# A change to a kernel

A Trainium2 kernel in Tile for eight cores. Each change is traced through the code before it is run; then its result is given, and at the end why.

## The inputs

From the reference program:

~~~python
D_MODEL = 1024
BATCH = 1
SEQ = 256
DEPTH = 2
GRID_W = 64
CTX_LEN = 256
HEAD_DIM = 64
D_MIX = D_MODEL
CONV_CH = D_MIX // 4
NA_HEADS = (3 * D_MIX // 8) // HEAD_DIM
NA_DIM = NA_HEADS * HEAD_DIM
SW_HEADS = (D_MIX - CONV_CH - NA_DIM) // HEAD_DIM
SW_KV_HEADS = 2
SW_DIM = SW_HEADS * HEAD_DIM
SW_KV_DIM = SW_KV_HEADS * HEAD_DIM
CONV_WIDTH = 3
NA_WIN_R = 8
NA_WIN_C = 16
NA_QB = 16
NA_KB = NA_QB + NA_WIN_C
SW_RADIUS = 128
SW_BLOCK = 128
ROPE_THETA = 10000.0
D_FF = 2816
N_EXPERTS = 8
TOP_K = 2
D_FF_EXPERT = 3584
N_DENSE = (DEPTH + 1) // 2
N_MOE = DEPTH // 2
EPS = 1e-6
NEG_INF = -1e30
Q_SPLITS = [CONV_CH, 2 * CONV_CH, 3 * CONV_CH, 3 * CONV_CH + NA_DIM]
KV_OFF = 3 * CONV_CH + NA_DIM + SW_DIM
KV_SPLITS = [NA_DIM, 2 * NA_DIM, 2 * NA_DIM + SW_KV_DIM]
KV_WIDTH = 2 * NA_DIM + 2 * SW_KV_DIM
D_IN = KV_OFF + KV_WIDTH
kernel_name = "hybrid_ctxprefix_conv_natten_swa_moe"
_drawn_inputs = setup_float32
def setup_float32(seed: int = 0) -> dict:
    key = jax.random.key(0)
    ks = iter(jax.random.split(key, 24))
    def nrm(shape, scale):
        return jax.random.normal(next(ks), shape, jnp.float32) * scale
    return {
        'x': nrm((BATCH, SEQ, D_MODEL), 1.0),
        'c': nrm((BATCH, D_MODEL), 1.0),
        'ctx': nrm((BATCH, CTX_LEN, D_MODEL), 1.0),
        'c_ctx': nrm((D_MODEL,), 1.0),
        'w_ada': nrm((DEPTH, D_MODEL, 6 * D_MODEL), 0.5 * D_MODEL ** -0.5),
        'b_ada': nrm((DEPTH, 6 * D_MODEL), 0.02),
        'g_norm1': 1.0 + nrm((DEPTH, D_MODEL), 0.02),
        'g_norm2': 1.0 + nrm((DEPTH, D_MODEL), 0.02),
        'w_in': nrm((DEPTH, D_MODEL, D_IN), D_MODEL ** -0.5),
        'conv_w': nrm((DEPTH, CONV_WIDTH, CONV_CH), CONV_WIDTH ** -0.5),
        'na_rpb': nrm((DEPTH, NA_HEADS, 2 * NA_WIN_R - 1, 2 * NA_WIN_C - 1), 0.1),
        'sw_sink': nrm((DEPTH, SW_HEADS), 0.5),
        'g_mix': 1.0 + nrm((DEPTH, D_MIX), 0.02),
        'w_out': nrm((DEPTH, D_MIX, D_MODEL), D_MIX ** -0.5),
        'ffn_w_gate': nrm((N_DENSE, D_MODEL, D_FF), D_MODEL ** -0.5),
        'ffn_w_up': nrm((N_DENSE, D_MODEL, D_FF), D_MODEL ** -0.5),
        'ffn_w_down': nrm((N_DENSE, D_FF, D_MODEL), D_FF ** -0.5),
        'w_router': nrm((N_MOE, D_MODEL, N_EXPERTS), D_MODEL ** -0.5),
        'moe_w_gate': nrm((N_MOE, N_EXPERTS, D_MODEL, D_FF_EXPERT), D_MODEL ** -0.5),
        'moe_w_up': nrm((N_MOE, N_EXPERTS, D_MODEL, D_FF_EXPERT), D_MODEL ** -0.5),
        'moe_w_down': nrm((N_MOE, N_EXPERTS, D_FF_EXPERT, D_MODEL), D_FF_EXPERT ** -0.5),
        'g_final': 1.0 + nrm((D_MODEL,), 0.02),
    }
def setup_float32(seed=0):
    import zlib
    import numpy as np
    out = dict(_drawn_inputs(seed))
    spreads = {}
    factors = {'g_norm1': 3.727,
     'g_norm2': 3.225,
     'na_rpb': 8.0,
     'sw_sink': 8.0,
     'g_mix': 4.162,
     'g_final': 2.737}
    for name, (base, spread) in spreads.items():
        noise = np.random.default_rng([zlib.crc32(name.encode()), seed]).standard_normal(out[name].shape)
        drawn = base * np.exp(spread * noise) if base else spread * noise
        out[name] = __import__('jax').numpy.asarray(drawn.astype(out[name].dtype))
    for name, factor in factors.items():
        out[name] = (out[name] * factor).astype(out[name].dtype)
    return out
def setup_inputs():
    return {k: jnp.asarray(v).astype(jnp.bfloat16) for k, v in setup_float32(0).items()}
~~~

## The kernel

This version passes the check below. Parts that the changes do not touch are left out, as marked.

~~~python
import numpy as np
import ml_dtypes
import concourse.bass as bass
from concourse import mybir
from contextlib import ExitStack
BF = mybir.dt.bfloat16
F16 = mybir.dt.float16
F32 = mybir.dt.float32
I16 = mybir.dt.int16
I32 = mybir.dt.int32
U32 = mybir.dt.uint32
ALU = mybir.AluOpType
# ... lines 13 to 17 left out
EPS = 1e-6
# ... lines 19 to 76 left out
def kernel(tc, ins, outs):
    nc = tc.nc
    V, S, G, T, Q = nc.vector, nc.scalar, nc.gpsimd, nc.tensor, nc.sync
# ... lines 80 to 84 left out
    with ExitStack() as es:
        cp = es.enter_context(tc.sbuf_pool(name="const", bufs=1))
        wk = es.enter_context(tc.sbuf_pool(name="work", bufs=2))
        NW = 11
# ... lines 89 to 119 left out
                    break
            chunks.append((dma, size))
            return dma
        ccb = cp.tile([128, 2], BF, name="ccb")
        wada = {}
# ... lines 125 to 131 stand in the diff
        Q.dma_start(out=xt[0][:], in_=ins["x"][0].rearrange("(t p) f -> p t f", p=128))
        pk = cp.tile([128, 512], BF, name="pk")
        Q.dma_start(out=pk[:], in_=d_pk[:, :])
        identb, rev, tri, rot = (pk[:, 128 * i:128 * i + 128] for i in range(4))
        rows1 = cp.tile([96, 128], BF, name="rows1")
        S.dma_start(out=rows1[:], in_=ins["b_ada"].rearrange("l (b c) -> (l b) c", c=128))
        rows2 = cp.tile([40, 128], BF, name="rows2")
        S.dma_start(out=rows2[0:16, :], in_=ins["g_norm1"].rearrange("l (b c) -> (l b) c", c=128))
        S.dma_start(out=rows2[16:32, :], in_=ins["g_norm2"].rearrange("l (b c) -> (l b) c", c=128))
# ... lines 141 to 154 stand in the diff
        V.memset(wcv[64:128], 0.0)
        mxad = wk.tile([128, 3648], I16, name="mxad", tag="mxad", bufs=1)
        adadst = mxad[:, 2112:3648].bitcast(F32)
        rcv_all = wk.tile([128, 2, 8, 256], F16, name="rcv_all", tag="rcv", bufs=1)
        ffn_tmp = wk.tile([128, 2304], F32, name="ffn_tmp", tag="ffn_tmp", bufs=1)
        NT = 3
        wd3 = [cp.tile([128, 1024], BF, name=f"wd3{i}") for i in range(NT)]
        bias_pad = [la_tile(512, BF) for _ in range(3)]
# ... lines 163 to 165 left out
        for st in range(2):
            V.memset(ucv[st][:], 0.0)
        wbank = ps("w", 1)
        def dummy(n):
            for _ in range(n):
# ... lines 171 to 176 left out
        s1 = (1 - s).with_bounds(min_val=0, max_val=1)
        cex = cp.tile([128, 2], F32, name="cex")
        S.activation(cex[:], ccb[:], ACT.Exp, scale=-1.0)
        V.tensor_scalar_add(cex[:], cex[:], 1.0)
        V.reciprocal(cex[:], cex[:])
        cact = cp.tile([128, 2], F16, name="cact")
        V.tensor_tensor(out=cact[:], in0=cex[:], in1=ccb[:], op=ALU.mult)
# ... lines 184 to 186 left out
        def load_rpb(l, eng, after=None):
            for u, (h, blk) in enumerate(((hA, s), (hA, s1), (hB, s))):
# ... lines 189 to 192 left out
                v = flat[bass.ds(off, 1)]
                for j in range(2):
                    ap = bass.AP(tensor=v.tensor, offset=v.offset + 31 * j - 48, ap=[[1, 64], [31, 4], [1, 64]])
# ... lines 196 to 201 left out
        def load_win(l):
            w = win[l] = big([128, 8, 480], BF, f"win{l}")
            src = ins["w_in"][l].rearrange("(k p) c -> p k c", p=128)
            def ld(lo, n, off, mx):
                off = off.with_bounds(min_val=0, max_val=mx)
                if l:
                    bulk(w[:, :, lo:lo + n], src[:, :, bass.ds(off, n)], 4 * 128 * 8 * n)
                else:
                    Q.dma_start(out=w[:, :, lo:lo + n], in_=src[:, :, bass.ds(off, n)])
# ... lines 211 to 225 left out
        xt[1] = big([128, 2, 1024], BF, "xt1")
        w0 = load_win(0)
        next(w0)
        Q.dma_start(out=xt[1][:], in_=ins["ctx"][0].rearrange("(t p) f -> p t f", p=128))
        next(w0)
        Q.dma_start(out=tab, in_=d_tab[bass.ds(a, 1)].rearrange("o p c -> p (o c)"))
        Q.dma_start(out=mask2[:], in_=d_mask[bass.ds((a * 2 + s).with_bounds(min_val=0, max_val=3), 1)].rearrange("o p (u t) -> p (o u) t", u=2))
        next(w0)
        n_coll = [0]
        def gather(dst, src, rearrange=False):
            n_coll[0] += 1
            with tc.high_priority(), tc.collective(replica_groups=RG, shared_outs=[dst], sems=1, stream=f"s{n_coll[0]}") as cc:
                (r,) = cc.sems
                if rearrange:
                    inc = cc.remote_dma_broadcast_einops(dst, src, remote_sem=r, rearrange="R p S f -> S p R f")
                else:
                    inc = cc.remote_dma_broadcast_einops(dst, src, remote_sem=r, repeat="R p f -> S p R f")
# ... lines 243 to 246 left out
        def ada_mm(pt, lo, i0, i1, wsrc):
            for i in range(i0, i1):
                w_, o_ = wsrc(lo + i)
                T.matmul(pt[:, 2 * i:2 * i + 2], lhsT=w_[:, o_:o_ + 128], rhs=cact[:], start=True, stop=True)
# ... lines 251 to 256 left out
        def ada_recv(l, lo, hi, dst):
            n = hi - lo
            red = wk.tile([128, n, 2], F32, name="adared", tag="adared", bufs=1)
            V.tensor_reduce(red[:].rearrange("p n t -> p (n t)"), dst.rearrange("p r c -> p c r"), axis=AX.X, op=ALU.add)
            V.tensor_tensor(out=ada[l][:, lo:hi, :], in0=red[:],
                            in1=badaT[:, 48 * l + lo:48 * l + hi].unsqueeze(2).to_broadcast([128, n, 2]), op=ALU.add)
# ... lines 263 to 267 left out
        load_rpb(0, G, hold["adasrc"])
# ... lines 269 to 273 left out
        for l in range(2):
            G.dma_start(out=cwb[:, l, :], in_=ins["conv_w"][l, :, bass.ds(pid * 32, 32)].rearrange("w c -> c w"))
        for i, h in ((0, hA), (1, hB)):
            G.dma_start(out=sinkb[:, i, :], in_=ins["sw_sink"][:, bass.ds((h - a * 6).with_bounds(min_val=0, max_val=5), 1)].rearrange("l o -> o l").partition_broadcast(128))
        for i, h in ((0, hA), (1, hB)):
            G.dma_start(out=gmb[64 * i:64 * i + 64, :], in_=ins["g_mix"][:, bass.ds((256 + h * 64).with_bounds(min_val=256, max_val=960), 64)].rearrange("l c -> c l"))
        G.dma_start(out=gmc[:], in_=ins["g_mix"][:, bass.ds(pid * 32, 32)].rearrange("l c -> c l"))
        G.dma_start(out=wrt[:], in_=ins["w_router"][0].rearrange("(k p) e -> p k e", p=128))
# ... lines 282 to 285 left out
        G.tensor_copy(cwf[:], cwb[:])
        G.tensor_scalar(nsink[:], in0=sinkb[:], scalar1=fsk, scalar2=osk, op0=ALU.mult, op1=ALU.add)
        G.tensor_scalar_mul(nsink[:], nsink[:], -1.0)
        dcw = cp.tile([32, 2, 3, 32], BF, name="dcw")
        for l in range(2):
            for w in range(3):
                G.tensor_scalar(dcw[:, l, w, :], in0=identb[0:32, 0:32], scalar1=cwf[:, l, w:w + 1], scalar2=None, op0=ALU.mult)
        G.tensor_copy(gm[:], gmb[:])
        G.tensor_copy(gmcf[:], gmc[:])
        ident = cp.tile([128, 128], F16, name="ident")
        identf = cp.tile([128, 128], F32, name="identf")
        ssx = cp.tile([128, 2, 2], F32, name="ssx")
        junk = la_tile(1024, BF)
        junk2 = la_tile(1024, BF)
        yy = {}
# ... lines 301 to 318 stand in the diff
            for t in range(2):
                V.scalar_tensor_tensor(d[:, t, 1, :], in0=ident[:], scalar=r[:, t:t + 1], in1=d[:, t, 0, :], op0=ALU.mult, op1=ALU.subtract)
            return d
        def transposes(st, d):
            xTp[st] = [mm() for _ in range(4)]
            for k in range(8):
                for t in range(2):
                    for h in range(2):
                        T.matmul(xTp[st][k // 2][:, (k % 2) * 256 + t * 128:(k % 2) * 256 + t * 128 + 128], lhsT=xt[st][:, t, k * 128:(k + 1) * 128], rhs=d[:, t, h, :], start=h == 0, stop=h == 1)
        def modulate_first(st, on_act=(1, 3, 5, 7)):
            yi = wk.tile([128, 8, 260], I16, name="yfirst", tag=f"yall{st}", bufs=1)
            y = yi[:].bitcast(F16)
            for k in range(8):
                src = xTp[st][k // 2][:, (k % 2) * 256:(k % 2) * 256 + 256]
                if k in on_act:
                    S.activation(y[:, k, 0:256], src, ACT.Identity, scale=aall[:, k, st:st + 1], bias=ada[0][:, k, st:st + 1])
                else:
                    V.tensor_scalar(y[:, k, 0:256], in0=src, scalar1=aall[:, k, st:st + 1], scalar2=ada[0][:, k, st:st + 1], op0=ALU.mult, op1=ALU.add)
            yy[st] = y
        def own_residual(st):
            pt = pst()
            for t in range(2):
                T.matmul(pt[:, t * 128:(t + 1) * 128], lhsT=xt[st][:, t, bass.ds(pid * 128, 128)], rhs=identb, start=True, stop=True)
            V.tensor_copy(xres[st][:], pt[:, 0:256])
# ... lines 343 to 345 left out
        bc = {}
        def split(r, n, nm):
            hl = wk.tile([128, 2, n], BF, name="hl" + nm, tag=f"hl{n}", bufs=2)
            V.tensor_copy(hl[:, 0, :], r)
            V.tensor_tensor(out=hl[:, 1, :], in0=r, in1=hl[:, 0, :], op=ALU.subtract)
            return hl
        def bcast(hl, cols, pt):
            for i, c in enumerate(cols):
                for h in range(2):
                    T.matmul(pt[:, i * 128:(i + 1) * 128], lhsT=hl[:, h, c:c + 1].to_broadcast([128, 128]), rhs=identb, start=h == 0, stop=h == 1)
# ... lines 356 to 365 stand in the diff
            pt = pst()
            bcast(hl, (0, 1), pt)
            Rb[st] = wk.tile([128, 256], F32, name="Rb", tag=f"Rb{st}", bufs=1)
            S.copy(Rb[st][:], pt[:, 0:256])
        def set_shift(l, j):
            t = shc[l, j] = cp.tile([128, 8, 2], F16, name=f"shc{l}{j}")
            V.tensor_copy(t[:], ada[l][:, 8 * j:8 * j + 8, :])
        def shift_cols(l, j, parts, name):
            pt = pst()
            for i, (w, c0, M) in enumerate(parts):
                for k in range(8):
                    T.matmul(pt[0:M, 2 * i:2 * i + 2], lhsT=w[:, k, c0:c0 + M], rhs=shc[l, j][:, k, :], start=k == 0, stop=k == 7)
            t = cp.tile([128, len(parts), 2], F32, name=name)
            for i0, i1 in ((i, j_) for i, j_ in spans([M for _, _, M in parts])):
                M = parts[i0][2]
                V.tensor_copy(t[0:M, i0:i1, :], pt[0:M, 2 * i0:2 * i1].rearrange("p (i t) -> p i t", t=2))
# ... lines 382 to 390 left out
        bias = {}
        for u in range(3):
            bias[0, u] = bias[1, u] = bias_pad[u]
        def make_bias(l):
            for u, half in ((0, 0), (1, 1), (2, 0)):
                pt = pst()
                T.matmul(pt[:, 0:256], lhsT=rev, rhs=rpf[l, u][:].rearrange("p r c -> p (r c)"), start=True, stop=True)
                V.scalar_tensor_tensor(bias[l, u][:, 0:256], in0=pt[:, 0:256], scalar=f8, in1=mask2[:, half, :], op0=ALU.mult, op1=ALU.add)
# ... lines 399 to 403 left out
        def proj(l, st, c0, M):
            pt = mm()
            for k in range(8):
                T.matmul(pt[0:M, 0:256], lhsT=win[l][:, k, c0:c0 + M], rhs=yy[st][:, k, 0:256], start=k == 0, stop=k == 7)
# ... lines 408 to 414 left out
        def put_v(l, st, pv):
            if l == 0:
                S.copy(vv[l][:, 2 * st:2 * st + 2, :], pv[:, 0:256].rearrange("p (t c) -> p t c", t=2))
            else:
                for t in range(2):
                    V.scalar_tensor_tensor(vv[l][:, 2 * st + t, :], in0=pv[:, t * 128:(t + 1) * 128], scalar=rcol[st][:, t:t + 1], in1=bc["v"][:, st, :], op0=ALU.mult, op1=ALU.add)
        def rope_in(l, pt):
# ... lines 422 to 424 left out
            else:
                V.tensor_tensor(out=q16[:], in0=pt[:, 0:256], in1=Rb[0][:], op=ALU.mult)
# ... lines 427 to 431 left out
        def rope_sum(q16, pr, outs_, cols=None):
            t1 = wk.tile([128, 256], F32, name="rt1", tag="rt1", bufs=1)
            t2 = wk.tile([128, 256], F32, name="rt2", tag="rt2", bufs=1)
            if cols is None:
                V.tensor_tensor(out=t1[:], in0=q16[:], in1=cos, op=ALU.mult)
                V.tensor_tensor(out=t2[:], in0=pr[:, 0:256], in1=sin, op=ALU.mult)
            else:
                V.scalar_tensor_tensor(t1[:], in0=q16[:], scalar=cols[0], in1=cos, op0=ALU.add, op1=ALU.mult)
                V.scalar_tensor_tensor(t2[:], in0=pr[:, 0:256], scalar=cols[1], in1=sin, op0=ALU.add, op1=ALU.mult)
            for dst, sl in outs_:
                V.tensor_tensor(out=dst, in0=t1[:, sl], in1=t2[:, sl], op=ALU.add)
        def q_tile(st):
            return wk.tile([128, 256], F16, name="qo", tag=f"qo{st}", bufs=1)
        def q_outs(qo):
            return [(qo[:, i * 128:(i + 1) * 128], bass.ds((blk * 128).with_bounds(min_val=0, max_val=128), 128)) for i, blk in ((0, s), (1, s1))]
        def conv_in(l, st, pc):
# ... lines 448 to 451 left out
            if l:
                h = wk.tile([32, 256], F32, name="cvh", tag="cvy1", bufs=1)
                S.copy(h[:], pc[0:32, 0:256])
                for t_, i in ((e[:, 0, :], 2), (h[:], 0), (e[:, 1, :], 1)):
                    G.tensor_tensor(out=t_, in0=t_, in1=Rb[st][0:32, :], op=ALU.mult)
                    G.tensor_scalar(t_, in0=t_, scalar1=bc["c"][:, i, st:st + 1], scalar2=None, op0=ALU.add)
                G.tensor_tensor(out=u[:, 1:257], in0=h[:], in1=e[:, 0, :], op=ALU.mult)
            else:
                V.tensor_tensor(out=u[:, 1:257], in0=pc[0:32, 0:256], in1=e[:, 0, :], op=ALU.mult)
            return pc, u, e
        def conv_taps(l, st, pc, u, e):
            for w in range(3):
                T.matmul(pc[0:32, 256:512], lhsT=dcw[:, l, w, :], rhs=u[:, w:w + 256], start=w == 0, stop=w == 2)
            y = wk.tile([32, 256], F32, name="cvy", tag=f"cvy{st}", bufs=1)
            V.tensor_tensor(out=y[:], in0=pc[0:32, 256:512], in1=e[:, 1, :], op=ALU.mult)
            return y
        def conv_pay(l, y, pay):
            for hh in range(2):
# ... lines 470 to 478 stand in the diff
                V.tensor_copy(spt[u][:, 512:513], nsink[:, u // 2, l:l + 1])
        def mixer(l, st, qo, conv, fill):
            nk = 4 if st == 0 else 2
            W = nk * 128
            k0 = 0 if st == 0 else 256
# ... lines 484 to 486 left out
            po = pss()
# ... lines 488 to 493 left out
            def soft(u):
                negm = wk.tile([128, 1], F32, name="negm", tag="negm", bufs=4)
                V.tensor_tensor_reduce(out=spt[u][:, c0:512], in0=pS[u][:, 0:W], in1=bias[l, u] if st == 0 else zb[:, 0:256],
                                       scale=-0.125, scalar=nsink[:, u // 2, l:l + 1], op0=ALU.add, op1=ALU.min, accum_out=negm[:])
                P[u] = wk.tile([128, 516], F16, name="P", tag="P", bufs=3)
                rs[u] = wk.tile([128, 1], F32, name="rs", tag="rs", bufs=4)
                S.activation(P[u][:, 0:W + 1], spt[u][:, c0:513], ACT.Exp, bias=negm[:], scale=-1.0, accum_out=rs[u][:])
            def diag(u):
                ri = wk.tile([128, 1], F32, name="ri", tag="ri", bufs=4)
                V.reciprocal(ri[:], rs[u][:])
# ... lines 504 to 511 left out
            def values(u):
                out_ = po2 if u == 2 else po
# ... lines 514 to 527 left out
            values(0)
            diag(2)
            y = conv_taps(l, st, *conv())
            turn(2)
            values(1)
# ... lines 533 to 546 stand in the diff
            p32 = payi[:, 256:264].bitcast(F32)
            V.tensor_copy(p32[:, 2:4], psm[:, 2:4])
            V.tensor_copy(p32[:, bass.ds(s1, 1)], psm[:, 1:2])
            V.tensor_copy(p32[:, bass.ds(s, 1)], psm[:, 0:1])
            if st:
                mx = mxad[:, 0:2112].rearrange("p (r c) -> p r c", r=8)
            else:
                mx = wk.tile([128, 8, 264], I16, name="mx", tag="mx0", bufs=1)[:]
            gather(mx, payi[:])
            return mx
        def load_wout(l):
            w = wout[l]
# ... lines 559 to 568 left out
        def own_cols():
            V.tensor_copy(gcol[:], colsT[:].rearrange("p (g k) -> p g k", k=8)[:, :, bass.ds(pid, 1)].rearrange("p g o -> p (g o)"))
        def own_ada(l, j0, j1):
            V.tensor_copy(adao[l][:, j0:j1, :],
                          ada[l][:].rearrange("p (j f) t -> p j f t", j=6)[:, j0:j1, bass.ds(pid, 1), :].rearrange("p j o t -> p j (o t)"))
        def a_own(l, j, gi, name):
            t = cp.tile([128, 2], F32, name=name)
            V.tensor_scalar(t[:], in0=adao[l][:, j, :], scalar1=1.0, scalar2=gcol[:, gi:gi + 1], op0=ALU.add, op1=ALU.mult)
            return t
        def outproj(l, st, mx):
            w = wout[l]
            sv = mx[:, :, 256:264].bitcast(F32)
# ... lines 581 to 587 stand in the diff
            res = []
            pc = mm()
            for half in range(2):
                for rr in range(8):
                    T.matmul(pc[:, half * 128:half * 128 + 128], lhsT=wcv[64:128, rr, half, :], rhs=m16[64:128, rr, 128:256], start=rr == 0, stop=rr == 7)
            res.append(pc[:, 0:256])
            both = mm()
            R = wk.tile([128, 768], F32, name="R", tag="R", bufs=1)
            p1 = pst()
            bcast(hl, range(4), p1)
            S.copy(R[:, 0:512], p1[:])
            for g in range(2):
                po = both[:, 256 * g:256 * g + 256]
                for blk in range(2):
                    for i in range(4):
# ... lines 603 to 605 left out
                        T.matmul(po[:, blk * 128:blk * 128 + 128], lhsT=w[0:K, rr, :], rhs=m16[0:K, rr, cs], start=i == 0, stop=i == 3)
                res.append(po)
                if g == 0:
                    p2 = pst()
                    bcast(hl, range(4, 6), p2)
                    S.copy(R[:, 512:768], p2[:, 0:256])
# ... lines 612 to 615 left out
            for i in range(3):
                V.tensor_tensor(out=m_[i], in0=res[i], in1=R[:, 256 * i:256 * i + 256], op=ALU.mult)
            V.tensor_tensor(out=m_[0], in0=m_[0], in1=m_[1], op=ALU.add)
            V.scalar_tensor_tensor(xres[st][:], in0=m_[2], scalar=g1, in1=xres[st][:], op0=ALU.mult, op1=ALU.add)
            V.scalar_tensor_tensor(xres[st][:], in0=m_[0], scalar=g1, in1=xres[st][:], op0=ALU.mult, op1=ALU.add)
            yield
        def send_norm(st, acol):
# ... lines 623 to 629 stand in the diff
                T.matmul(pt[:, t:t + 1], lhsT=sq[:, t * 128:(t + 1) * 128], rhs=onesb[:], start=True, stop=True)
            V.tensor_copy(yi[:, 256:260].bitcast(F32), pt[:, 0:2])
            yai = wk.tile([128, 8, 260], I16, name="yall", tag=f"yall{st}", bufs=1)
            gather(yai[:], yi[:])
            yy[st] = yai[:].bitcast(F16)
            return yai
        fw = {}
        def load_ffn():
            fw["g"] = big([128, 8, 352], BF, "fg")
            fw["u"] = big([128, 8, 352], BF, "fu")
            fw["d"] = big([128, 3, 1024], BF, "fd")
            for nm, key in (("g", "ffn_w_gate"), ("u", "ffn_w_up")):
                for h in range(4):
                    bulk(fw[nm][:, 2 * h:2 * h + 2, :], ins[key][0].rearrange("(k p) f -> p k f", p=128)[:, 2 * h:2 * h + 2, :])
# ... lines 644 to 647 left out
        class Ffn:
# ... lines 649 to 651 left out
            def gate_up(self, m):
                st = self.st
                M = 128 if m < 2 else 96
                ig, iu = (m, 2 + m) if m < 2 else (4, 5)
                pg, pu = mm(), mm()
                for pt, w in ((pg, fw["g"]), (pu, fw["u"])):
                    for k in range(8):
                        T.matmul(pt[0:M, 0:256], lhsT=w[:, k, m * 128:m * 128 + M], rhs=yy[st][:, k, 0:256], start=k == 0, stop=k == 7)
                if m == 0:
                    norm_rows(st, self.hl)
                yield
                R = Rb[st]
# ... lines 664 to 676 stand in the diff
                snd = wk.tile([128, 8, 256], F16, name="snd", tag=f"snd{st}", bufs=1)
                for f2 in range(4):
                    pd = mm()
                    for ff in range(2):
                        f = 2 * f2 + ff
                        for m in range(3):
                            M = 128 if m < 2 else 96
                            T.matmul(pd[:, ff * 256:ff * 256 + 256], lhsT=fw["d"][0:M, m, f * 128:(f + 1) * 128], rhs=self.act[0:M, m, :], start=m == 0, stop=m == 2)
# ... lines 685 to 692 left out
            def reduce(self):
# ... lines 694 to 697 left out
                V.scalar_tensor_tensor(xres[st][:], in0=pa[:, 0:256], scalar=adao[0][:, 5, st:st + 1], in1=xres[st][:], op0=ALU.mult, op1=ALU.add)
# ... lines 699 to 706 left out
        extra = {NW: "rcv", NW + 1: "ffn_tmp", NW + 2: "mxad", NW + 3: "wo_all"}
        NP = NW + len(extra)
        def piece_tile(q, shape, name):
            if q in extra:
                return wk.tile(shape, BF, name=name, tag=extra[q], bufs=1)
            return big(shape, BF, name)
        def load_piece(q):
            e, j = divmod(q, 3)
            if j < 2:
                gu = piece_tile(q, [128, 4, 896], f"gu{j}")
                for c0, nm in ((0, "moe_w_gate"), (448, "moe_w_up")):
                    src = ins[nm][0, e].rearrange("(k p) f -> p k f", p=128)
# ... lines 719 to 732 left out
        def small(shape, nm, dt=F32):
            return wk.tile(shape, dt, name=nm, tag=nm, bufs=1)
        class Route:
            pass
        route = Route()
        def route_consts():
# ... lines 739 to 741 left out
            V.tensor_scalar_mul(da[:, 128:136], wrt[:, bass.ds(pid, 1), :].rearrange("p o e -> p (o e)"), a21)
            route.da = da
# ... lines 744 to 749 left out
            route.shr = shr
            w32 = small([128, 8, 8], "wr32")
            V.tensor_copy(w32[:], wrt[:])
            pt = pst()
            for k in range(8):
                T.matmul(pt[:, 0:8], lhsT=ada[1][:, 24 + k, 0:1].to_broadcast([128, 128]), rhs=w32[:, k, :], start=k == 0, stop=k == 7)
            route.sw = cp.tile([128, 8], F32, name="swr")
            V.tensor_copy(route.sw[:], pt[:, 0:8])
            dgf = cp.tile([128, 128], F32, name="dgf")
            V.tensor_scalar_mul(dgf[:], identf[:], gcol[:, 4:5])
            route.dgf = dgf
        def send_tok(diag, extra, nm):
            w = 1 + extra
# ... lines 763 to 769 stand in the diff
            for t in range(2):
                T.matmul(pts[t][:, 128 + extra:129 + extra], lhsT=sq[:, t * 128:(t + 1) * 128], rhs=onesb[:], start=True, stop=True)
            for t in range(2):
                if t:
                    S.copy(y[:, t * 128:(t + 1) * 128], pts[t][:, 0:128])
                else:
                    V.tensor_copy(y[:, t * 128:(t + 1) * 128], pts[t][:, 0:128])
                V.tensor_copy(pi[:, 256 + 2 * w * t:256 + 2 * w * (t + 1)].bitcast(F32), pts[t][:, 128:128 + w])
            ya = wk.tile([128, 8, 256 + 4 * w], I16, name="tall" + nm, tag="yall0", bufs=1)
# ... lines 779 to 785 stand in the diff
            ohs[e] = wk.tile([128, 2, 256], BF, name="oh", tag="P", bufs=3)
            for t in range(2):
                V.tensor_scalar(ohs[e][:, t, :], in0=iota1, scalar1=route.lp[:, t, e:e + 1], scalar2=None, op0=ALU.is_equal)
        def receive_tokens():
            ya, st, R = route.ya, route.st, route.R
            lb = route.lb = wk.tile([128, 10240], I16, name="lb", tag="la", bufs=1)
            G.memset(lb[:], 0)
            L = small([128, 2, 8], "L")
            v8 = small([128, 2, 8], "v8")
            ix = small([128, 2, 8], "ix", U32)
            V.tensor_tensor(out=L[:], in0=st[:, :, 0:8], in1=R[:].unsqueeze(2).to_broadcast([128, 2, 8]), op=ALU.mult)
            V.tensor_tensor(out=L[:], in0=L[:], in1=route.sw[:].unsqueeze(1).to_broadcast([128, 2, 8]), op=ALU.add)
# ... lines 798 to 800 left out
            d21 = small([128, 2], "d21")
            V.tensor_tensor(out=d21[:], in0=v8[:, :, 1], in1=v8[:, :, 0], op=ALU.subtract)
            ixf = small([128, 2, 2], "ixf")
            V.tensor_copy(ixf[:], ix[:, :, 0:2])
            e1, e2 = small([128, 2, 8], "e1"), small([128, 2, 8], "e2")
            l1, l2 = small([128, 2, 8], "l1"), small([128, 2, 8], "l2")
            sl = small([128, 2, 16], "sl", BF)
            ib = [ixf[:, :, j:j + 1].to_broadcast([128, 2, 8]) for j in range(2)]
            V.tensor_tensor(out=e1[:], in0=iota8, in1=ib[0], op=ALU.is_equal)
            V.tensor_tensor(out=e2[:], in0=iota8, in1=ib[1], op=ALU.is_equal)
            V.tensor_tensor(out=sl[:, :, 0:8], in0=e1[:], in1=e2[:], op=ALU.add)
            V.tensor_tensor(out=l1[:], in0=iota8, in1=ib[0], op=ALU.is_gt)
            V.tensor_tensor(out=l2[:], in0=iota8, in1=ib[1], op=ALU.is_gt)
            V.tensor_tensor(out=sl[:, :, 8:16], in0=l1[:], in1=l2[:], op=ALU.add)
# ... lines 815 to 820 left out
            cnt = small([1, 16], "cnt", I32)
            V.tensor_scalar(cnt[0:1, 0:8], in0=pq[0:1, 0:8], scalar1=1.0, scalar2=None, op0=ALU.max)
            V.tensor_copy(cnt[0:1, 8:16], pq[0:1, 8:16])
            lp = small([128, 2, 8], "lp")
            V.scalar_tensor_tensor(lp[:].rearrange("p t e -> p (t e)"), in0=pq[:, 16:32], scalar=1.0,
                                   in1=sl[:, :, 0:8], op0=ALU.add, op1=ALU.mult)
            base = small([128, 8], "bs")
            V.tensor_copy(base[:], pq[:, 8:16])
            route.cnt, route.lp, route.base, route.e1, route.e2 = cnt, lp, base, e1, e2
            one_hot(0)
            h2f = lb[:, 6144:8192].bitcast(F16).rearrange("p (t r c) -> p t r c", t=2, r=8)
            h2t = wk.tile([128, 2, 8, 128], BF, name="h2t", tag="snd0", bufs=1)
            for t in range(2):
                S.activation(h2f[:, t], ya[:, :, t * 128:(t + 1) * 128], ACT.Copy, scale=R[:, t:t + 1])
# ... lines 835 to 848 stand in the diff
            V.scalar_tensor_tensor(ap_[:], in0=route.lp[:], scalar=-1.0, in1=route.base[:].unsqueeze(1).to_broadcast([128, 2, 8]), op0=ALU.add, op1=ALU.add)
            sj = small([128, 2, 2], "sj")
            for j, e_ in ((0, route.e1), (1, route.e2)):
                m_ = small([128, 2, 8], f"sjm{j}")
                V.tensor_tensor(out=m_[:], in0=ap_[:], in1=e_[:], op=ALU.mult)
                V.tensor_reduce(sj[:, j, :], m_[:], axis=AX.X, op=ALU.add)
            route.sg = wk.tile([128, 4, 256], F16, name="sg", tag="mx0", bufs=1)
            route.gt = [wk.tile([128, 512], F16, name="gtm", tag="PT", bufs=2) for _ in range(2)]
            gu_ = wk.tile([128, 512], F16, name="gtu", tag="R", bufs=1)
            for t, gt in enumerate(route.gt):
                G.tensor_scalar(gt[:], in0=iota0, scalar1=sj[:, 0, t:t + 1], scalar2=g[:, 0, t:t + 1], op0=ALU.is_equal, op1=ALU.mult)
                G.tensor_scalar(gu_[:], in0=iota0, scalar1=sj[:, 1, t:t + 1], scalar2=g[:, 1, t:t + 1], op0=ALU.is_equal, op1=ALU.mult)
                G.tensor_tensor(out=gt[:], in0=gt[:], in1=gu_[:], op=ALU.add)
        def combine(j):
            pt = pst()
            for t in range(2):
                T.matmul(pt[:, t * 128:(t + 1) * 128], lhsT=route.gt[t][:, j * 128:(j + 1) * 128], rhs=ident[:], start=True, stop=True)
            V.tensor_copy(route.sg[:, j, :], pt[:, 0:256])
# ... lines 867 to 872 left out
        def experts():
# ... lines 874 to 876 left out
            lb = route.lb
# ... lines 878 to 882 left out
            route.rcv = rcv
            regs = {}
            def prep(e):
                n = nc.values_load(route.cnt[0:1, e:e + 1], engines=[PE_, AC_], min_val=1, max_val=256, skip_runtime_bounds_check_because=why)
                base = nc.values_load(route.cnt[0:1, 8 + e:9 + e], engines=[AC_, DV_], min_val=256 if e == 7 else 0, max_val=512, skip_runtime_bounds_check_because=whyb)
# ... lines 888 to 893 left out
            def gather_e(e, part):
                r1, a1, a2, _ = regs[e]
                oh, hg = ohs[e], hgs[e % 2]
                for k2 in part:
                    P = pst()[:].rearrange("p (a c) -> p a c", a=2)
                    for kk in range(2):
                        k = 2 * k2 + kk
                        for t in range(2):
                            T.matmul(P[:, kk, :].shape_from_register(r1), lhsT=route.h2t[:, t, k, :], rhs=oh[:, t, :].shape_from_register(r1), start=t == 0, stop=t == 1)
                    S.activation(hg[:, 2 * k2:2 * k2 + 2, :].shape_from_register(a2), P.shape_from_register(a2), ACT.Copy)
            def gate_up(e, between):
                r1, a1, a2, _ = regs[e]
# ... lines 906 to 909 left out
                for u, (bk, half) in enumerate(where):
# ... lines 911 to 913 left out
                    if u == 1:
                        S.activation(s_[64:128, 0:2, :].shape_from_register(a2), Ps[0][0:64].shape_from_register(a2), ACT.Silu)
                        S.activation(s_[0:64, 1:3, :].shape_from_register(a2), Ps[0][64:128].shape_from_register(a2), ACT.Silu)
                    if u == 3:
                        S.activation(s_[64:128, 2:4, :].shape_from_register(a2), Ps[1][0:64].shape_from_register(a2), ACT.Silu)
                        S.activation(s_[0:64, 3, :].shape_from_register(a1), Ps[1][64:128, 0, :].shape_from_register(a1), ACT.Silu)
                        V.tensor_tensor(out=act[0:64, 3, :], in0=Ps[1][64:128, 1, :], in1=s_[64:128, 0, :], op=ALU.mult)
                    if u == 5:
                        V.tensor_tensor(out=act[:, 0:2, :], in0=Ps[2], in1=s_[:, 1:3, :], op=ALU.mult)
                    if u == 6:
                        V.tensor_tensor(out=act[:, 2, :], in0=Ps[3][:, 0, :], in1=s_[:, 3, :], op=ALU.mult)
            def down(e, part):
# ... lines 926 to 928 left out
                for f2 in part:
# ... lines 930 to 935 left out
                    dst = ysl[:, 2 * f2:2 * f2 + 2, bass.ds(base, 256)]
                    if f2 % 2:
                        S.copy(dst, P)
                    else:
                        V.tensor_copy(dst, P)
            def send(h):
                if h == 0:
# ... lines 943 to 949 stand in the diff
            gather_e(0, range(4))
            for e in range(8):
                def between(u):
                    if e and u == (4 if e < 7 else 0):
                        down(e - 1, (0, 1))
# ... lines 955 to 978 left out
        def finish():
            ysum = wk.tile([128, 4, 128], F16, name="ysum", tag="oacc", bufs=1)
            for h in range(2):
                pt = pst()
                for jj in range(2):
# ... lines 984 to 990 stand in the diff
            V.scalar_tensor_tensor(xres[0][:], in0=pa[:, 0:256], scalar=adao[1][:, 5, 0:1], in1=xres[0][:], op0=ALU.mult, op1=ALU.add)
            ya, _, R = send_tok(route.dgf[:], 0, "f")
            ob = wk.tile([128, 2, 8, 128], BF, name="ob", tag="snd1", bufs=1)
            for t in range(2):
                V.tensor_scalar_mul(ob[:, t], ya[:, :, t * 128:(t + 1) * 128], R[:, t:t + 1])
                Q.dma_start(out=out[0, t * 128:(t + 1) * 128, :], in_=ob[:, t].rearrange("p r c -> p (r c)"))
        def filler(*work):
            todo = list(work)
            def fill(n=1):
                for _ in range(n):
# ... lines 1001 to 1021 left out
        V.scalar_tensor_tensor(aall[:], in0=ada[0][:, 8:16, :], scalar=1.0, in1=colsT[:, 0:8].unsqueeze(2).to_broadcast([128, 8, 2]), op0=ALU.add, op1=ALU.mult)
# ... lines 1023 to 1088 left out
            ada_recv(0, 16, 48, hold["d01"])
            set_shift(0, 3)
            own_cols()
            own_ada(0, 2, 6)
            hold["a20"] = a_own(0, 4, 2, "a20")
# ... lines 1094 to 1102 stand in the diff
            bc["c"] = t[0:32, 3:6, :]
            hl = split(t[:, 0:3, :].rearrange("p i t -> p (i t)"), 6, "bm")
            pt = pst()
            bcast(hl, (4, 5), pt)
            for i in range(2):
                for h in range(2):
                    T.matmul(pt[:, 256 + 2 * i:258 + 2 * i], lhsT=rot, rhs=hl[:, h, 2 * i:2 * i + 2], start=h == 0, stop=h == 1)
            bc["v"] = cp.tile([128, 2, 128], F32, name="bcv")
            V.tensor_copy(bc["v"][:], pt[:, 0:256].rearrange("p (t c) -> p t c", t=2))
            rb = cp.tile([128, 4], F32, name="bcr")
            V.tensor_copy(rb[:], pt[:, 256:260])
            bc["k"] = (t[:, 0, 0:1], rb[:, 0:1])
            bc["q"] = (t[:, 1, 0:1], rb[:, 2:3])
            bc["kc"] = t[:, 0, 1:2]
        def ada1():
            pt = mm()
            ada_mm(pt, 0, 0, 48, lambda i: (wada[1, i // 24], (i % 24) * 128))
            hold["d1"] = ada_gather(pt, 48)
        ox = outproj(0, 0, mxx)
        def send_x2():
            next(ox)
# ... lines 1124 to 1129 stand in the diff
        ffn_cols()
        ada1()
        for t_ in wd3:
            V.memset(t_[64:128, :], 0.0)
        dummy(4)
# ... lines 1135 to 1157 left out
        fx.down()
        next(gc[1])
        next(gc[0])
        next(gc[1])
        next(gc[2])
# ... lines 1163 to 1168 stand in the diff
        set_shift(1, 0)
        own_ada(1, 0, 6)
        a11 = a_own(1, 1, 1, "a11")
        yx = send_norm(0, a11[:, 0:1])
        fc.down()
# ... lines 1174 to 1187 left out
        rope_sum(qk, prk, [(kT[1][:, 0:256], slice(0, 256))], bc["k"])
        prq = rope_rot(qq_)
        qx = q_tile(0)
        rope_sum(qq_, prq, q_outs(qx), bc["q"])
# ... lines 1192 to 1196 left out
        norm_rows(1, hlc)
        kc32 = wk.tile([128, 256], F32, name="kc32", tag="rt1", bufs=1)
        V.tensor_tensor(out=kc32[:], in0=pkc[:, 0:256], in1=Rb[1][:], op=ALU.mult)
        V.tensor_scalar(kT[1][:, 256:512], in0=kc32[:], scalar1=bc["kc"], scalar2=None, op0=ALU.add)
        pvc = proj_v(1, 1)
# ... lines 1202 to 1207 stand in the diff
            pass
        load_pieces(14, 15)
        dummy(6)
        route.ya, route.st, route.R = send_tok(route.da[:], 8, "m")
        expert_banks()
# ... lines 1213 to 1216 left out
~~~

## The check

Each version is built for the chip and then run in the instruction-level simulator with its race detector on. The run must end, and the outputs must be finite and agree with the reference within bounds. A version can fail by a data race, a semaphore race, a deadlock, NaN or inf, wrong values, a read of memory that it has not written, or a refusal by the build. The simulator fills memory that was never written with NaN and refuses most reads of bytes that still belong to an earlier tile. Tile gives a tile its slot at its first write; tiles of one tag take their slots in the order in which the code first writes them, while other ready work may be reordered; a deadlock over slots is found when the kernel is built.

## Change 1, to the kernel above

~~~diff
--- before.py
+++ after.py
@@ -125,7 +125,7 @@
         xt = {}
         Q.dma_start(out=ccb[:, 0:1], in_=ins["c"].rearrange("o p -> p o"))
         S.dma_start(out=ccb[:, 1:2], in_=ins["c_ctx"][:].unsqueeze(1))
-        S.preload_act_table_set("natural_log_exp_and_others")
+        S.preload_act_table_set("exp_and_others")
         wada[0, 0] = big([128, 2048], BF, "wada00")
         Q.dma_start(out=wada[0, 0][:], in_=ins["w_ada"][0, :, 0:2048])
         xt[0] = big([128, 2, 1024], BF, "xt0")
@@ -141,14 +141,8 @@
         S.dma_start(out=rows2[32:40, :], in_=ins["g_final"].rearrange("(b c) -> b c", c=128))
         zb = cp.tile([128, 512], BF, name="zb")
         V.memset(zb[:], 0.0)
-        epst = cp.tile([128, 1], F32, name="epst")
-        V.memset(epst[:], EPS)
-        onef = cp.tile([128, 1], F32, name="onef")
-        V.memset(onef[:], 1.0)
         onesb = cp.tile([128, 1], BF, name="onesb")
         V.memset(onesb[:], 1.0)
-        ones15 = cp.tile([128, 1], BF, name="ones15")
-        V.memset(ones15[:], 1.5)
         wo_all = wk.tile([128, 4096], BF, name="wo_all", tag="wo_all", bufs=1)
         wout = [wo_all[:, 1024 * l:1024 * l + 1024].rearrange("p (r c) -> p r c", c=128) for l in range(2)]
         wcv = wo_all[:, 2048:4096].rearrange("p (r h c) -> p r h c", h=2, c=128)
@@ -301,18 +295,16 @@
         xres = {st: cp.tile([128, 256], F32, name=f"xres{st}") for st in range(2)}
         xTp = {}
         aall = cp.tile([128, 8, 2], F32, name="aall")
-        def rstd(ssum_ap, n, inv_n, nm):
-            ln = wk.tile([128, n], F32, name="ln" + nm, tag="rst_l", bufs=3)
-            S.activation(ln[:], ssum_ap, ACT.Ln, scale=inv_n, bias=epst[:])
+        def rstd(mean, n, nm):
             r = wk.tile([128, n], F32, name="r" + nm, tag=f"rst_r{n}", bufs=4)
-            S.activation(r[:], ln[:], ACT.Exp, scale=-0.5)
-            return r, ln
+            G.tensor_scalar(r[:], in0=mean, scalar1=EPS, scalar2=-0.5, op0=ALU.add, op1=ALU.pow)
+            return r
         def sumsq_v(st):
-            V.tensor_tensor_reduce(out=junk2, in0=xt[st][:, 0, :], in1=xt[st][:, 0, :], scale=1.0, scalar=0.0, op0=ALU.mult, op1=ALU.add, accum_out=ssx[:, st, 0:1])
+            V.tensor_tensor_reduce(out=junk2, in0=xt[st][:, 0, :], in1=xt[st][:, 0, :], scale=1.0 / 1024, scalar=0.0, op0=ALU.mult, op1=ALU.add, accum_out=ssx[:, st, 0:1])
         def sumsq_s(st):
-            S.activation(junk, xt[st][:, 1, :], ACT.Square, accum_out=ssx[:, st, 1:2])
+            S.activation(junk, xt[st][:, 1, :], ACT.Square, scale=1.0 / 32, accum_out=ssx[:, st, 1:2])
         def first_diag(st):
-            r, _ = rstd(ssx[:, st, :], 2, 1.0 / 1024, f"f{st}")
+            r = rstd(ssx[:, st, :], 2, f"f{st}")
             d = wk.tile([128, 2, 2, 128], F16, name="fdg", tag="PT", bufs=2)
             for t in range(2):
                 V.tensor_scalar_mul(d[:, t, 0, :], ident[:], r[:, t:t + 1])
@@ -356,10 +348,7 @@
         def norm_cols(st, yai, nm):
             ssum = wk.tile([128, 2], F32, name="ssum", tag="ssum", bufs=2)
             V.tensor_reduce(ssum[:], yai[:, :, 256:260].bitcast(F32).rearrange("p r c -> p c r"), axis=AX.X, op=ALU.add)
-            ln = wk.tile([128, 2], F32, name="ln" + nm, tag="rst_l", bufs=3)
-            S.activation(ln[:], ssum[:], ACT.Ln, scale=1.0 / 1024, bias=epst[:])
-            r = wk.tile([128, 2], F32, name="r" + nm, tag="rst_r2", bufs=4)
-            S.activation(r[:], ln[:], ACT.Exp, scale=-0.5)
+            r = rstd(ssum[:], 2, nm)
             rcol[st] = r
             return split(r[:], 2, "n")
         def norm_rows(st, hl):
@@ -470,9 +459,9 @@
                 V.tensor_scalar_mul(pay[64 + 32 * hh:96 + 32 * hh, 128:256], y[:, 128 * hh:128 * hh + 128], gmcf[:, l:l + 1])
         def conv_sums(y, psm):
             sq = wk.tile([32, 256], BF, name="cvsq", tag="cvsq", bufs=1)
-            S.activation(sq[:], y[:], ACT.Square)
-            for t in range(2):
-                T.matmul(psm[:, 2 + t:3 + t], lhsT=sq[:, t * 128:(t + 1) * 128], rhs=ones15[0:32, :], start=True, stop=True)
+            S.activation(sq[:], y[:], ACT.Square, scale=1.0 / 16)
+            for t in range(2):
+                T.matmul(psm[:, 2 + t:3 + t], lhsT=sq[:, t * 128:(t + 1) * 128], rhs=onesb[0:32, :], start=True, stop=True)
         spt = [la_tile(516, F32) for u in range(3)]
         def set_sinks(l):
             for u in range(3):
@@ -533,14 +522,14 @@
             conv_pay(l, y, pay)
             g_ = gm[:, l:l + 1]
             sq = wk.tile([128, 256], BF, name="asq", tag="asq", bufs=2)
-            S.activation(sq[0:64, :], po[0:64, 0:256], ACT.Square)
+            S.activation(sq[0:64, :], po[0:64, 0:256], ACT.Square, scale=384 ** -0.5)
             V.tensor_scalar_mul(pay[0:64, 0:256], po[0:64, 0:256], g_[0:64])
             fill()
             po2 = mm()
             values(2)
             psm = pst()
             conv_sums(y, psm)
-            S.activation(sq[64:128, 0:128], po2[64:128, 0:128], ACT.Square)
+            S.activation(sq[64:128, 0:128], po2[64:128, 0:128], ACT.Square, scale=384 ** -0.5)
             V.tensor_scalar_mul(pay[64:128, 0:128], po2[64:128, 0:128], g_[64:128])
             T.matmul(psm[:, 1:2], lhsT=sq[0:64, 128:256], rhs=onesb[0:64, :], start=True, stop=True)
             T.matmul(psm[:, 0:1], lhsT=sq[:, 0:128], rhs=onesb[:], start=True, stop=True)
@@ -581,7 +570,7 @@
             ms = wk.tile([128, 3, 2], F32, name="ms", tag="ms", bufs=2)
             V.tensor_reduce(ms[:, 0, :], sv[:, :, 2:4].rearrange("p r c -> p c r"), axis=AX.X, op=ALU.add)
             V.tensor_reduce(ms[:, 1:3, :], sv[:, :, 0:2].rearrange("p (g q) c -> p g c q", g=2), axis=AX.X, op=ALU.add)
-            r, _ = rstd(ms[:].rearrange("p g c -> p (g c)"), 6, 1.0 / 384, "o")
+            r = rstd(ms[:].rearrange("p g c -> p (g c)"), 6, "o")
             hl = split(r[:], 6, "o")
             m16 = mx.bitcast(F16)
             yield
@@ -623,7 +612,7 @@
             yi = wk.tile([128, 260], I16, name="ysrc", tag=f"ysrc{st}", bufs=1)
             y = yi[:].bitcast(F16)
             sq = wk.tile([128, 256], BF, name="xsq", tag="xsq", bufs=1)
-            S.activation(sq[:], xres[st][:], ACT.Square)
+            S.activation(sq[:], xres[st][:], ACT.Square, scale=1.0 / 32)
             V.tensor_scalar_mul(y[:, 0:256], xres[st][:], acol)
             pt = pst()
             for t in range(2):
@@ -664,13 +653,10 @@
                 g_, e_, u_ = (ffn_tmp[:, 512 * i + 256 * (turn[0] % 2):512 * i + 256 * (turn[0] % 2) + 256] for i in range(3))
                 turn[0] += 1
                 V.tensor_tensor(out=g_[0:M, :], in0=pg[0:M, 0:256], in1=R[0:M, :], op=ALU.mult)
-                S.activation(e_[0:M, :], g_[0:M, :], ACT.Exp, scale=-1.0, bias=bc["nf"][0:M, ig, st:st + 1])
-                S.activation(e_[0:M, :], e_[0:M, :], ACT.Ln, bias=onef[0:M])
-                S.activation(e_[0:M, :], e_[0:M, :], ACT.Exp, scale=-1.0)
+                S.activation(e_[0:M, :], g_[0:M, :], ACT.Silu, bias=bc["f"][0:M, ig, st:st + 1])
                 V.tensor_tensor(out=u_[0:M, :], in0=pu[0:M, 0:256], in1=R[0:M, :], op=ALU.mult)
                 yield
-                V.scalar_tensor_tensor(g_[0:M, :], in0=g_[0:M, :], scalar=bc["f"][0:M, ig, st:st + 1], in1=e_[0:M, :], op0=ALU.add, op1=ALU.mult)
-                V.scalar_tensor_tensor(self.act[0:M, m, :], in0=u_[0:M, :], scalar=bc["f"][0:M, iu, st:st + 1], in1=g_[0:M, :], op0=ALU.add, op1=ALU.mult)
+                V.scalar_tensor_tensor(self.act[0:M, m, :], in0=u_[0:M, :], scalar=bc["f"][0:M, iu, st:st + 1], in1=e_[0:M, :], op0=ALU.add, op1=ALU.mult)
                 yield
             def down(self):
                 st = self.st
@@ -763,7 +749,7 @@
             pi = wk.tile([128, 256 + 4 * w], I16, name="tsrc" + nm, tag="ysrc0", bufs=1)
             y = pi[:].bitcast(F16)
             sq = wk.tile([128, 256], BF, name="xsq", tag="xsq", bufs=1)
-            S.activation(sq[:], xres[0][:], ACT.Square)
+            S.activation(sq[:], xres[0][:], ACT.Square, scale=1.0 / 32)
             pts = [mm(), mm()]
             for t in range(2):
                 T.matmul(pts[t][:, 0:128 + extra], lhsT=xres[0][:, t * 128:(t + 1) * 128], rhs=diag, start=True, stop=True)
@@ -779,7 +765,7 @@
             gather(ya[:], pi[:])
             st = small([128, 2, w], "tst" + nm)
             V.tensor_reduce(st[:].rearrange("p t w -> p (t w)"), ya[:, :, 256:256 + 4 * w].bitcast(F32).rearrange("p r c -> p c r"), axis=AX.X, op=ALU.add)
-            R, _ = rstd(st[:, :, extra], 2, 1.0 / 1024, nm)
+            R = rstd(st[:, :, extra], 2, nm)
             return ya[:].bitcast(F16), st, R
         ohs = {}
         def one_hot(e):
@@ -835,14 +821,12 @@
                 V.tensor_tensor(out=h2t[:, t], in0=h2f[:, t], in1=route.shr[:].rearrange("p (r c) -> p r c", c=128), op=ALU.add)
             route.h2t = h2t
             ex = route.ex = small([128, 2], "ex")
-            S.activation(ex[:], d21[:], ACT.Exp)
+            S.activation(ex[:], d21[:], ACT.Tanh, scale=0.5)
             gates()
         def gates():
             g = route.g = small([128, 2, 2], "gt")
-            t1 = small([128, 2], "gt1")
-            V.tensor_scalar_add(t1[:], route.ex[:], 1.0)
-            V.reciprocal(g[:, 0, :], t1[:])
-            V.tensor_tensor(out=g[:, 1, :], in0=g[:, 0, :], in1=route.ex[:], op=ALU.mult)
+            V.tensor_scalar(g[:, 1, :], in0=route.ex[:], scalar1=0.5, scalar2=0.5, op0=ALU.mult, op1=ALU.add)
+            V.tensor_scalar(g[:, 0, :], in0=route.ex[:], scalar1=-0.5, scalar2=0.5, op0=ALU.mult, op1=ALU.add)
         def slots():
             g = route.g
             ap_ = small([128, 2, 8], "apos")
@@ -943,7 +927,6 @@
                     both = wk.tile([128, 2, 8, 256], F16, name="mrcv", tag="rcv", bufs=1)
                     rcv.extend(both[:, i] for i in range(2))
                 gather(rcv[h], ysl[:, :, 256 * h:256 * h + 256], rearrange=True)
-            S.preload_act_table_set("silu_and_others")
             prep(0)
             prep(1)
             one_hot(1)
@@ -984,7 +967,6 @@
                     for r in range(8):
                         T.matmul(pt[:, jj * 128:(jj + 1) * 128], lhsT=route.rcv[h][:, r, jj * 128:(jj + 1) * 128], rhs=ident[:], start=r == 0, stop=r == 7)
                 V.tensor_copy(ysum[:, 2 * h:2 * h + 2, :].rearrange("p j f -> p (j f)"), pt[:, 0:256])
-            S.preload_act_table_set("natural_log_exp_and_others")
             pa = pst()
             for j in range(4):
                 T.matmul(pa[:, 0:256], lhsT=ysum[:, j, :], rhs=route.sg[:, j, :], start=j == 0, stop=j == 3)
@@ -1094,9 +1076,6 @@
         def ffn_cols():
             parts = [(fw["g"], 0, 128), (fw["g"], 128, 128), (fw["u"], 0, 128), (fw["u"], 128, 128), (fw["g"], 256, 96), (fw["u"], 256, 96)]
             bc["f"] = shift_cols(0, 3, parts, "bcf")
-            bc["nf"] = cp.tile([128, 6, 2], F32, name="bcnf")
-            for i0, i1, M in ((0, 4, 128), (4, 6, 96)):
-                V.tensor_scalar_mul(bc["nf"][0:M, i0:i1, :], bc["f"][0:M, i0:i1, :], -1.0)
         def mix_cols():
             w = win[1]
             t = shift_cols(1, 0, [(w, WK, 128), (w, WQ, 128), (w, WV, 128), (w, WC, 32), (w, WC + 32, 32), (w, WC + 64, 32)], "bcm")
@@ -1124,6 +1103,7 @@
             hold["yx"] = send_norm(0, hold["a20"][:, 0:1])
         fill = filler(lambda: (dummy(3), next(ox)), lambda: (next(ox), after_ada01()), send_x2, lambda: dummy(1))
         mxc = mixer(0, 1, hold["q"], lambda: hold["c"], fill)
+        S.preload_act_table_set("silu_and_others")
         load_pieces(3, 5)
         yx = hold["yx"]
         set_sinks(1)
@@ -1163,6 +1143,7 @@
         next(gc[1])
         next(gc[2])
         next(gc[2])
+        S.preload_act_table_set("exp_and_others")
         load_pieces(5, 7)
         fx.reduce()
         ada_recv(1, 0, 48, hold["d1"])
@@ -1202,6 +1183,7 @@
         load_pieces(9, 14)
         fill = filler(lambda: dummy(3), lambda: (put_v(1, 1, pvc), dummy(1)), lambda: dummy(2), nothing)
         mxx = mixer(1, 0, qx, lambda: cvx, fill)
+        S.preload_act_table_set("silu_and_others")
         route_consts()
         dummy(3)
         for _ in outproj(1, 0, mxx):
~~~

### Trace

1. Hunks in order.
 - Line 128: the first table preload becomes `exp_and_others`.
 - Constants: `epst`, `onef`, `ones15` removed; `onesb` stays.
 - `rstd`: tag `rst_l` gone, one GpSimd `tensor_scalar` (add, pow) into tag `rst_r{n}`, a single return value. `sumsq_v` gets scale 1/1024, `sumsq_s` 1/32.
 - `norm_cols` calls `rstd`.
 - `conv_sums`: scale 1/16, `onesb[0:32, :]`.
 - Mixer: both squares get `384 ** -0.5`.
 - `outproj`, `send_norm`, `send_tok`: pre-scaled squares, new `rstd` signature.
 - `Ffn.gate_up`: Exp/Ln/Exp and a multiply become one Silu; `bc["nf"]` removed.
 - Router gates: Exp becomes Tanh, tile `gt1` removed.
 - Preloads: two removed, four placed around the mixers and the FFN.

2. Does every mean keep its divisor? First norm: `ssx[:, st, 0:1]` receives sum(x*x)/1024. The position of `scale` is fixed by `soft`, where `scale=-0.125` multiplies (pS + bias) and the bias has been multiplied by `f8`, so the scale applies to the op0 result. Column 1 receives Square(x/32), which is x²/1024. Each column is one token tile of 1024 features, so both are means, as the old `1.0 / 1024` made them.

3. Mixer statistics. Old conv: 1.5 * sum(y²) / 384 = sum(y²)/256. New: (y/16)² = y²/256 summed by ones. CONV_CH is 256, and `ms[:, 0, :]` sums all 8 ranks with 32 channels each, 256 in all. The attention groups sum 4 ranks; (384^-0.5)² = 1/384. All squares reaching those columns must be scaled: `sq[0:64, :]` covers rows 0 to 63 for columns 0:128 and 128:256, and `sq[64:128, 0:128]` covers the third unit. The two matmuls read `sq[0:64, 128:256]` and `sq[:, 0:128]`, so both contributors carry the factor and none is read unscaled.

4. `send_norm` and `send_tok`: Square(xres/32) over 128 features per rank, added over 8 ranks, gives sum/1024. In `send_tok` the ones column is `128 + extra`, received as `st[:, :, extra]`; with extra = 8, w = 9, the router columns 0:8 come from `xres` through `diag`, not from `sq`, and remain unscaled. With extra = 0 it is column 0. The factor 1/32 is a power of two, so bf16 rounding of the squares is unchanged; the 384^-0.5 factor only moves bf16 rounding points.

5. Is the GpSimd instruction legal? Inputs are `ssx[:, st, :]`, `ssum[:]`, `ms[:]` flattened to [128, 6] and `st[:, :, extra]` of [128, 2] with step w. All are SBUF fp32 tiles, output `r` is SBUF fp32 of n = 2 or 6. No PSUM operand, which matters because the Trainium skill (PSUM) bars GpSimd from PSUM. Two immediates, ops add then pow: (mean + 1e-6)^-0.5. The old Exp(-0.5 * Ln(mean + eps)) is the same function. Whether this engine's `tensor_scalar` accepts `pow` the Trainium skill does not say; `tensor_scalar` itself is used on G for `dcw` and `nsink` with mult and add. This remains a residual risk. No mean can be negative, so pow gets a positive base.

6. Who writes and reads `r`? Producers of the mean are V reductions, the `sumsq_v` accumulator and the S accumulator; consumers are V and S. All accesses are through tiles, so the cross-engine waits are generated, including G after V. GpSimd cores own 16 partitions each and `r` stays in its own partitions, so no neighbouring G instruction exchanges partitions with it. Could G's queue form a cycle? `r` needs only earlier reductions, and gathers later in the code depend on it; every core has the same order, so the new edge points forward.

7. Slots. `rst_r2` and `rst_r6` keep 4 slots. `norm_cols` already allocated one `rst_r2` per call, and now does so through `rstd` once, so the rotation is the same. Removing `rst_l`, `gt1` and four const tiles only frees bytes.

8. Names removed. The printed uses of `epst` were `rstd` and `norm_cols`; of `onef` and `bc["nf"]`, `gate_up`; of `ones15`, `conv_sums`; all are changed. `rstd`'s callers are `first_diag`, `norm_cols`, `outproj`, `send_tok`, and each takes one value now. Uses in left-out lines cannot be excluded from the print.

9. FFN. Old: e = exp(-ln(1 + exp(-(g + f)))) = sigmoid(g + f), then (g + f) * e, then (u + fu) times that. New: e = Silu(g + f) from input `g_` and bias `bc["f"][0:M, ig, st:st + 1]`, then (u + fu) * e. For m = 2, M = 96, ig = 4, iu = 5; `shift_cols` writes rows 0:M of those columns, so no unwritten row is read. Is `e_` overwritten before the last multiply by the turn%2 reuse? The old code read `e_`, `u_` and `g_` in that same stage after the same `yield`; now only `e_` and `u_` live that long, over the same span, and tile dependencies order any reuse.

10. Router. d21 = v1 - v0. Old g1 = exp(d)/(1 + exp(d)) = sigmoid(d) = 0.5 + 0.5 tanh(d/2); g0 = 1 - g1 = 0.5 - 0.5 tanh(d/2). New `scale=0.5` gives tanh(d/2), with coefficients 0.5 on index 1 and -0.5 on index 0. At d = 0 both are 0.5; at d = -20, g0 is about 1 and g1 about 0. Signs agree. `slots` reads `g[:, 0, t:t+1]` for e1 and `g[:, 1, ...]` for e2, both written by V first.

11. Tables. Exp in `cex` comes first, under `exp_and_others`. `mixer(0, 1)` precedes the silu preload; the exp preload follows the gate_up stages and precedes layer 1's mixer; the silu preload precedes Tanh and the expert Silus. If the scheduler moves a preload across an Exp, or Tanh is absent from the silu set, is the result garbage? The Trainium skill (ScalarE) warns that a missing function gives a wrong, smooth result, but states that a back-end pass puts a load before every activation needing one. So a misplaced hint costs time only.

12. Weighing. All algebra closes: divisors, gate signs, Silu form. No new cross-engine access lies outside tiles, no space grows. The riskiest new access is the G `pow` reading freshly reduced means, ordered by the tile dependency on `ssx`, `ssum`, `ms` or `st`. Its acceptance by the builder is the main uncertainty, followed by hidden uses of removed names. The forecast is a pass.

Verdict before the run: it passes the check (chance of passing: 88 in 100).

### Result

The version was refused by the build.

~~~text
AssertionError: tensor_scalar on nc.gpsimd: op0=add and op1=pow must each be one of bypass, add, subtract, mult, max, min, is_equal, is_gt, is_ge, is_le, is_lt, the Pool engine's TENSOR_SCALAR op set (neuron-cc: NCC_IXCG966 "Instruction engine check failed (Pool)"; a bit-vector op pair is a Vector-engine-only form there, NCC_IBIR766). not_equal and the bit-vector ops run on nc.vector.tensor_scalar; divide, pow, mod and abs_max on neither engine's tensor_scalar
~~~

## Trying a fix

The message refuses `tensor_scalar` on `nc.gpsimd` with op0=add and op1=pow: pow is outside the listed Pool set, and neither engine's `tensor_scalar` takes it. The line is `G.tensor_scalar(r[:], in0=mean, scalar1=EPS, scalar2=-0.5, op0=ALU.add, op1=ALU.pow)`, which change 1 put into `rstd` for Ln and Exp; it is the only printed pow. Step 5 left this open, and step 12 forecast a pass. Moving the line to V would be refused too. A repair has to supply (mean + EPS)^-0.5 from admitted operations, without Ln, so that the choice of `exp_and_others` and `silu_and_others` stands. Inside `rstd` one patch serves all callers: an estimate from the fp32 bit pattern, i * -0.5 + 1597463007, then two Newton steps y * (1.5 - 0.5 * x * y * y), all with add and mult on V.

~~~diff
--- before.py
+++ after.py
@@ -298,5 +298,14 @@
         def rstd(mean, n, nm):
             r = wk.tile([128, n], F32, name="r" + nm, tag=f"rst_r{n}", bufs=4)
-            G.tensor_scalar(r[:], in0=mean, scalar1=EPS, scalar2=-0.5, op0=ALU.add, op1=ALU.pow)
+            xe = wk.tile([128, n], F32, name="xe" + nm, tag="rst_x", bufs=2)
+            q = wk.tile([128, n], F32, name="nq" + nm, tag="rst_q", bufs=2)
+            gi = wk.tile([128, n], I32, name="gi" + nm, tag="rst_g", bufs=2)
+            V.tensor_scalar_add(xe[:], mean, EPS)
+            V.tensor_copy(q[:], xe[:].bitcast(I32))
+            V.tensor_scalar(gi[:], in0=q[:], scalar1=-0.5, scalar2=1597463007.0, op0=ALU.mult, op1=ALU.add)
+            for y in (gi[:].bitcast(F32), r[:]):
+                V.scalar_tensor_tensor(q[:], in0=y, scalar=-0.5, in1=y, op0=ALU.mult, op1=ALU.mult)
+                V.tensor_tensor(out=q[:], in0=q[:], in1=xe[:], op=ALU.mult)
+                V.scalar_tensor_tensor(r[:], in0=q[:], scalar=1.5, in1=y, op0=ALU.add, op1=ALU.mult)
             return r
         def sumsq_v(st):
~~~

No pow remains in print. Fp32 rounding of the large integers shifts the estimate by about 1e-5, beside its own 3.5 percent; two Newton steps leave about 5e-6. Casts from and to integers follow `ixf` and `cnt`. Six small slots replace three of `rst_l` and the removed constants. Risks are the fp32-to-int32 bitcast, a table or left-out use of a removed name that the refusal hid, and the error bounds. A pass is likelier. Chance of passing: 80 in 100.

The patched version passed the check.

The run confirms that the operations now in `rstd` are accepted and that the outputs stay within bounds; the patched version was not run on a chip. The patch cures the fault. It gives up the single GpSimd instruction: nine Vector instructions, three scratch tags and an approximate root take its place. Both Silu preloads, the Tanh gates and the pre-scaled squares stay. No other printed place needs mending.

## Why change 1 failed

The deciding rule stands in the build's message: each op of a Pool `tensor_scalar` must belong to a fixed set, and the refusal names only the two operations, not shapes, dtypes or slots. Before the change the power never reached that instruction, because `rstd` and `norm_cols` formed it with `ACT.Ln` and `ACT.Exp` on ScalarE.

On a chip. The build refuses this version, so no program exists and nothing reaches a chip.

The trace in hindsight. Step 5 went wrong. It asked "Is the GpSimd instruction legal?", settled the memory and dtype side, and then left the operation itself as "a residual risk". The support offered, that `tensor_scalar` is already used on G "with mult and add", showed two members of the set and nothing about `pow`. The printed code held a warning: every other printed G instruction that takes an op uses only add, mult or `is_equal`. That did not prove a ban; the op list stands in the message, and a reader who knows it decides the case from the one changed line.

Step 12 named the acceptance of `pow` as the main uncertainty, so the place was found but not decided. The divisor arithmetic of steps 2 to 4 holds, and the patched version keeps those scales. Step 1 also miscounts the table preloads: besides the changed first one, the diff adds three, not four; the failure does not turn on it.

To carry over. When a change puts arithmetic into a `tensor_scalar`, on GpSimd or on the Vector engine, check `op0` and `op1` each against the op set that engine accepts for that instruction. Calls of the same instruction with other ops do not show that a new op is legal.
